# A change to a kernel

A Trainium2 kernel in raw Bass for eight cores. Each change is traced through the code before it is run; then its result is given, and at the end why.

## The inputs

From the reference program:

~~~python
D_MODEL = 1024
BATCH = 8
SEQ = 8192
DEPTH = 1
DEC_BATCH = 16
DEC_SEQ = 32
PAST_LEN = 2048
CHUNK = 64
SGU_CHUNK = 128
N_SGU_HEADS = 4
SGU_WIDTH = D_MODEL // 2
SGU_HEAD_DIM = SGU_WIDTH // N_SGU_HEADS
N_CONV_GROUPS = 4
CONV_WIDTH = D_MODEL // 2
CONV_K = 3
MIX_WIDTH = SGU_WIDTH + CONV_WIDTH
IN_PROJ = 2 * SGU_WIDTH + 3 * CONV_WIDTH
N_MEM = 256
N_MEM_HEADS = 4
MEM_HEAD_DIM = D_MODEL // N_MEM_HEADS
D_FF = -(-8 * D_MODEL // (3 * 256)) * 256
ALPHA = (2.0 * DEPTH) ** 0.25
BETA = (8.0 * DEPTH) ** -0.25
LN_EPS = 1e-5
kernel_name = 'hybrid_sgu_shortconv_memxattn_step'
def setup_inputs(seed: int = 0) -> dict:
    key = jax.random.key(seed)
    ks = iter(jax.random.split(key, 40))
    nrm = lambda shape, scale: jax.random.normal(next(ks), shape, jnp.float32) * scale
    gain = lambda shape: 1.0 + nrm(shape, 0.01)
    L = DEPTH
    return {
        'x_prompt': nrm((BATCH, SEQ, D_MODEL), 1.0),
        'x_sample': nrm((DEC_BATCH, DEC_SEQ, D_MODEL), 1.0),
        'cache_mem_k': nrm((L, DEC_BATCH, N_MEM, N_MEM_HEADS, MEM_HEAD_DIM), 1.0),
        'cache_mem_v': nrm((L, DEC_BATCH, N_MEM, N_MEM_HEADS, MEM_HEAD_DIM), BETA),
        'state_conv': nrm((L, DEC_BATCH, CONV_K - 1, CONV_WIDTH), 1.0),
        'mem_prompt': nrm((BATCH, N_MEM, D_MODEL), 1.0),
        'w_in': nrm((L, D_MODEL, IN_PROJ), D_MODEL ** -0.5),
        'sgu_ln_g': gain((L, N_SGU_HEADS, SGU_HEAD_DIM)),
        'sgu_ln_b': nrm((L, N_SGU_HEADS, SGU_HEAD_DIM), 0.01),
        'w_s': nrm((L, N_SGU_HEADS, SGU_CHUNK, SGU_CHUNK), SGU_CHUNK ** -0.5),
        'b_s': gain((L, N_SGU_HEADS, SGU_CHUNK)),
        'w_conv': nrm((L, CONV_K, CONV_WIDTH), CONV_K ** -0.5),
        'w_out': nrm((L, MIX_WIDTH, D_MODEL), BETA * MIX_WIDTH ** -0.5),
        'ln_mix_g': gain((L, D_MODEL)),
        'ln_mix_b': nrm((L, D_MODEL), 0.01),
        'w_q': nrm((L, D_MODEL, D_MODEL), D_MODEL ** -0.5),
        'w_mem_k': nrm((L, D_MODEL, D_MODEL), D_MODEL ** -0.5),
        'w_mem_v': nrm((L, D_MODEL, D_MODEL), BETA * D_MODEL ** -0.5),
        'w_mem_o': nrm((L, D_MODEL, D_MODEL), BETA * D_MODEL ** -0.5),
        'ln_mem_g': gain((L, D_MODEL)),
        'ln_mem_b': nrm((L, D_MODEL), 0.01),
        'w_gate': nrm((L, D_MODEL, D_FF), D_MODEL ** -0.5),
        'w_up': nrm((L, D_MODEL, D_FF), D_MODEL ** -0.5),
        'w_down': nrm((L, D_FF, D_MODEL), BETA * D_FF ** -0.5),
        'ln_ffn_g': gain((L, D_MODEL)),
        'ln_ffn_b': nrm((L, D_MODEL), 0.01),
    }
~~~

## The kernel

This version passes the check below. Parts that the changes do not touch are left out, as marked.

~~~python
import contextlib
import numpy as np
import concourse.bass as bass
import concourse.mybir as mybir
from concourse.bass_utils import run_bass_kernel_spmd
F32 = mybir.dt.float32
BF16 = mybir.dt.bfloat16
FP16 = mybir.dt.float16
AF = mybir.ActivationFunctionType
ALU = mybir.AluOpType
AX = mybir.AxisListType
D = 1024
# ... lines 13 to 15 left out
NCORES = 8
# ... lines 17 to 47 left out
        self.dma = stream is not None
# ... lines 49 to 51 left out
        self.size = size
# ... lines 53 to 60 left out
class Sched:
# ... lines 62 to 71 left out
    def op(self, eng, fn, cost, key, reads=(), writes=(), dwrites=(), dma=None, size=0):
# ... lines 73 to 89 left out
        if dma is not None and dma in self.stream_last:
# ... lines 91 to 234 left out
    def emit(self, final_wait_eng="sync"):
# ... lines 236 to 266 left out
        with contextlib.ExitStack() as st:
            sems = {e: st.enter_context(nc.semaphore("s_" + e)) for e in COMPUTE}
            dsems = {s: st.enter_context(nc.semaphore("d_" + s)) for s in self.stream_cnt}
# ... lines 270 to 297 left out
def c_dve(n, psum=False):
    return ((146 if psum else 64) + n) / 960.0 + (0.0 if psum else 0.08)
def c_act(n, ptrs=0):
    return 0.162 + n * 0.000844 + 0.093 * ptrs
def c_pool(n):
    return 0.25 + 0.0021 * n
def c_pe(n, k=1):
    return k * max(0.058, 0.00042 * n)
def build(NT):
# ... lines 307 to 310 left out
    def din(name, shape, dt=F32):
        return nc.dram_tensor(name, shape, dt, kind="ExternalInput").ap()
    def dout(name, shape, dt=F32):
        return nc.dram_tensor(name, shape, dt, kind="ExternalOutput").ap()
# ... lines 315 to 330 left out
    w_mo = din("w_mem_o", [D, D])
# ... lines 332 to 338 left out
    mk_o = dout("mem_k_prompt", [256, D])
    mv_o = dout("mem_v_prompt", [256, D])
# ... lines 341 to 349 left out
    midx = {n: i for i, n in enumerate(mnames)}
    wscM = nc.dram_tensor("wscM", [len(mnames), 128, 2048], BF16, kind="Internal").ap()
# ... lines 352 to 354 left out
    with contextlib.ExitStack() as st:
        def T(name, shape, dt):
            return st.enter_context(nc.sbuf_tensor(name, shape, dt))
        RM = 5
        RF = 4
        mring = [T("mring%d" % i, [128, 2048], BF16) for i in range(RM)]
        fring = [T("fring%d" % i, [128, 2048], FP16) for i in range(RF)]
        stg = T("stg", [128, 3840], F32)
        xres = [T("xres%d" % i, [128, 4, D], F32) for i in range(2)]
        xT = T("xT", [128, 8, 512], BF16)
        mixT = T("mixT", [128, 8, 512], BF16)
# ... lines 366 to 368 left out
        x2T = T("x2T", [128, 8, 512], FP16)
# ... lines 370 to 372 left out
        vb = T("vb", [128, 4, 512], BF16)
        xin = T("xin", [128, 512], F32)
        acc = T("acc", [128, 512], F32)
        tb = T("tb", [128, 512], F32)
# ... lines 377 to 388 left out
        identb = T("identb", [128, 128], BF16)
        identh = T("identh", [128, 128], FP16)
# ... lines 391 to 408 left out
        S = Sched(nc, 8)
        B = {}
        def buf(name):
            if name not in B:
                B[name] = Buf(name)
            return B[name]
        def bufs(*names):
            return [buf(n) for n in names]
        def alias(new, old):
            ops = []
            for o in old:
                ops.extend(o.writers)
                ops.extend(o.readers)
                ops.extend(o.prev)
            for n in new:
                n.readers.extend(ops)
        KEY = [0.0]
        SPAN = [0.0, 1.0, 0.0, 1.0]
        def span(base, length, total):
            SPAN[0], SPAN[1], SPAN[2], SPAN[3] = base, length, 0.0, total
            KEY[0] = base
        def op(eng, fn, cost, reads=(), writes=(), dwrites=(), dma=None, size=0, dk=0.0):
            if eng == "tensor":
                SPAN[2] += cost
                KEY[0] = SPAN[0] + SPAN[1] * min(1.0, SPAN[2] / SPAN[3])
            return S.op(eng, fn, cost, KEY[0] + dk, reads, writes, dwrites, dma, size)
        def ld(fn, reads, writes, stream, size, dk=-0.04, dwrites=()):
            return op("sync", fn, 0.07, reads, writes, dwrites, stream, size, dk)
        nleases = {"F": 0, "M": 0}
        def lease(kind):
            nleases[kind] += 1
            return Lease(kind, nleases[kind] - 1)
        def bk(L):
            return banks[L.bank]
# ... lines 443 to 459 left out
        def gl(fn, writes, stream, size=1000):
# ... lines 461 to 478 left out
        L = lease("M")
# ... lines 480 to 483 left out
        L = lease("M")
# ... lines 485 to 490 left out
        L = lease("M")
# ... lines 492 to 500 left out
        L = lease("M")
        def f(e, L=L):
            for h in range(4):
                e.matmul(bk(L)[:, h * 128:(h + 1) * 128], lhsT=cx[0][:, h * 128:(h + 1) * 128], rhs=tb[:, h * 128:(h + 1) * 128],
                         start=(h == 0), stop=False, skip_group_check=True)
            return e.matmul(bk(L)[:, :], lhsT=sg[1][0:1, 0:128], rhs=sg[0][0:1, :], start=False, stop=True, skip_group_check=True)
        op("tensor", f, 2.0, reads=bufs("cx0", "tb", "sg0", "sg1"), writes=[L])
        op("vector", lambda e, L=L: e.tensor_copy(out=Bsb[:].rearrange("p h i -> p (h i)"), in_=bk(L)[:]), 0.7, reads=[L], writes=bufs("Bsb"))
        L = lease("M")
        def f(e, L=L):
            for h in range(4):
                e.matmul(bk(L)[:, h * 64:(h + 1) * 64], lhsT=cx[0][0:64, h * 128:(h + 1) * 128], rhs=acc[0:64, h * 64:(h + 1) * 64],
                         start=(h == 0), stop=False, skip_group_check=True)
            return e.matmul(bk(L)[:, 0:256], lhsT=sg[1][0:1, 0:128], rhs=sg[1][0:1, 128:384], start=False, stop=True, skip_group_check=True)
        op("tensor", f, 2.0, reads=bufs("cx0", "acc", "sg1", "sg1x"), writes=[L])
        op("vector", lambda e, L=L: e.tensor_copy(out=Bss[:].rearrange("p h i -> p (h i)"), in_=bk(L)[:, 0:256]), 0.5, reads=[L], writes=bufs("Bss"))
        alias(bufs("cxh0"), bufs("cx0"))
# ... lines 518 to 523 stand in the diff
        def stage(src, a):
            i = sctr[0] % 5
            sctr[0] += 1
            ap, bl = stg_slots[i]
            view = ap[:, 0:a * src.shape[2]].rearrange("p (a n) -> p a n", a=a)
            ld(lambda e: e.dma_start(out=view, in_=src), (), bl, "sl%d" % i, a * src.shape[2] * 512)
            return view, bl
        def cast(dst, src, reads, dwrites, n=1024, scale=None):
# ... lines 532 to 540 stand in the diff
        for k in range(2):
            msrc["v%d" % k] = [krows(w_in, k * 512 + j * 256, 2, 512, 512) for j in range(2)]
            for n in range(2):
                for nm, w in (("o", w_out), ("mk", w_mk), ("mv", w_mv), ("q", w_q)):
                    msrc["%s%d%d" % (nm, n, k)] = [krows(w, k * 512 + j * 256, 2, n * 512, 512) for j in range(2)]
        for m in range(4):
# ... lines 547 to 558 stand in the diff
                for j in range(2):
# ... lines 560 to 573 stand in the diff
            nb = src.shape[1] // 128
            def f(e):
                v = bk(L)[:].bitcast(dt)
                for c in range(nb):
                    r = e.transpose(v[:, c * SP:(c + 1) * SP], src[:, c * 128:(c + 1) * 128], idt[0:SP, 0:SP])
                return r
            op("tensor", f, nb * 0.056, reads=(sbuf_ if isinstance(sbuf_, list) else [sbuf_]) + [ib], writes=[L])
            op("scalar", lambda e: e.activation(out=dst, in_=bk(L)[:].bitcast(dt)[:, 0:nb * SP].rearrange("p (c t) -> p c t", c=nb),
                                                func=AF.Copy), c_act(nb * SP), reads=[L], writes=dbufs)
        xctr = [0]
        def nx16():
            i = xctr[0] % NX16
            xctr[0] += 1
            return x16[i], buf("x16_%d" % i)
        hflat = hT[:].rearrange("p k t -> p (k t)").bitcast(BF16)
        xflat = Xb[:].rearrange("p k t -> p (k t)").bitcast(BF16)
        x2flat = x2T[:].rearrange("p k t -> p (k t)").bitcast(BF16)
        memT = Tb[:].rearrange("p a k t -> p (a k t)").bitcast(BF16)[:, 0:2048].rearrange("p (k t) -> p k t", k=8)
        KT = x2flat[:, 0:2048].rearrange("p (k t) -> p k t", k=8)
        VT = x2flat[:, 2048:4096].rearrange("p (k t) -> p k t", k=8)
        WqT = hflat[:, 0:8192].rearrange("p (k t) -> p k t", k=8)
# ... lines 595 to 609 stand in the diff
                            v = bk(L)[:].bitcast(BF16)
                            for d2 in range(2):
                                for r in range(4):
                                    d = dp * 2 + d2
                                    x = e.transpose(v[:, (d2 * 4 + r) * 128:(d2 * 4 + r + 1) * 128],
                                                    t[:, r * 512 + d * 128:r * 512 + (d + 1) * 128], identb[:])
                            return x
                        op("tensor", f, 0.5, reads=[b, buf("identb")], writes=[L])
                        op("scalar", lambda e, L=L, dh=dh, dp=dp, rh=rh: e.activation(
# ... lines 619 to 636 stand in the diff
                for r in range(4):
                    L = lease("M")
                    def f(e, L=L, r=r):
                        if w == 0:
                            for hh in range(2):
                                for dc in range(2):
                                    x = e.matmul(bk(L)[:, hh * 256:(hh + 1) * 256],
                                                 lhsT=WqT[:, (n * 2 + hh) * 2 + dc, (kh * 4 + r) * 128:(kh * 4 + r + 1) * 128],
                                                 rhs=KT[:, (n * 2 + hh) * 2 + dc, :], start=(hh == 0 and dc == 0), stop=(dc == 1),
                                                 skip_group_check=True)
                        else:
                            h = kh * 2 + r // 2
                            mc = r % 2
# ... lines 650 to 653 left out
                    op("tensor", f, 0.43, reads=bufs(*(("WqT", "KT0", "KT1") if w == 0 else ("wmo", "VT0", "VT1"))), writes=[L])
                    cctr[0] += 1
                    dstp = pc[pi][:, r * 512:(r + 1) * 512]
                    if cctr[0] % 2:
                        op("scalar", lambda e, L=L, dstp=dstp: e.activation(out=dstp, in_=bk(L)[:], func=AF.Copy), c_act(512),
                           reads=[L], dwrites=bufs("pc%d" % pi))
                    else:
# ... lines 661 to 690 stand in the diff
                        ap, b = fold(w, n, kh)
                        nme = "%s%d%d" % ("ag"[w], n, kh)
                        ld(lambda e, ap=ap, nme=nme: e.dma_start(out=wscM[midx[nme]], in_=ap), [b], bufs("W" + nme),
                           "pc%d" % ((pctr[0] - 1) % 2), 524288)
# ... lines 695 to 722 stand in the diff
            alias([buf(n) for n in hbufs()], bufs("WqT", "pc0"))
            alias([buf("X_%d" % p) for p in range(6)], bufs("pc1"))
            alias([buf("x2_%d_%d" % (k, s)) for k in range(2) for s in range(4)], bufs("KT0", "KT1", "VT0", "VT1"))
            alias(bufs("T1", "T2", "T4"), bufs("memT0", "memT1"))
            alias([buf("fr%d" % i) for i in range(RF)], bufs("wmo"))
        def hbufs():
            return ["h%d%d_%d" % (F, t, p) for F in range(2) for t in range(2) for p in range(6)]
# ... lines 730 to 743 left out
        def fload(src, names):
            ap, nm = fslot()
# ... lines 746 to 748 left out
            dst = ap[:, 0:n]
            if len(src.shape) == 3:
                dst = dst.rearrange("p (a n) -> p a n", a=src.shape[1])
            ld(lambda e: e.dma_start(out=dst, in_=src), bufs(*names), bufs(nm), nm, n * 256)
            return ap, buf(nm)
        def ffirst(units, n, dram, name):
            ap, nm = fslot()
            for src, a, dst, scale in units:
                v, bl = stage(src, a)
# ... lines 758 to 760 left out
        def gpiece(p, F, kh, first):
# ... lines 762 to 768 left out
            for mat, w in ((0, w_gate), (1, w_up)):
                src = krows(w, kh * 512, 4, F * 1408 + p * 256, n)
# ... lines 771 to 773 left out
        def dpiece(kh, nh, cg, first):
# ... lines 775 to 781 left out
            for c in range(0, nk, 2):
                a = min(2, nk - c)
                src = krows(w_down, (kh * 11 + cg * 4 + c) * 128, a, nh * 512, 512)
# ... lines 785 to 787 left out
        def sum_unit(kind, a, b, key):
# ... lines 789 to 806 left out
            def tt(d, x, y, o, rd, wr):
                op("vector", lambda e: e.tensor_tensor(out=v[:, d, :], in0=v[:, x, :], in1=v[:, y, :], op=o), 0.45, reads=rd, writes=wr)
            b0, b1, b2, b3 = [buf("su%d_%d" % (i, q)) for q in range(4)]
# ... lines 810 to 824 left out
        def ctx(pos):
            c = Ctx()
            c.smp, c.SP, c.ns, c.last = False, 128, 4, pos == NPOS - 1
            c.xr, c.xrn = xres[pos % 2], "xr%d" % (pos % 2)
            c.xT, c.xTn, c.mixT, c.mxn, c.vb, c.vbn, c.x2T, c.x2n = xT, "xT", mixT, "mx", vb, "vb", x2T, "x2"
# ... lines 830 to 837 stand in the diff
        CS.xT, CS.xTn = m3[:, 0:512].rearrange("p (k t) -> p k t", k=8), "xTS"
        CS.mixT, CS.mxn = m3[:, 512:1024].rearrange("p (k t) -> p k t", k=8), "mxS"
        PTs = [CS.mixT, m3[:, 1024:1536].rearrange("p (k t) -> p k t", k=8)]
        CS.vb, CS.vbn = m3[:, 1536:2048].rearrange("p (s d) -> p s d", s=1), "vbS"
        m4 = mring[4][:].bitcast(FP16)
        CS.x2T, CS.x2n = m4[:, 0:512].rearrange("p (k t) -> p k t", k=8), "x2S"
        hS = m4[:, 512:1920].rearrange("p (k t) -> p k t", k=22)
        DS = Bss[:].rearrange("p h i -> p (h i)").bitcast(FP16)[:, 0:256].rearrange("p (k t) -> p k t", k=4)
        CS.rows = xs
        CS.col = 4
        def xrb(c, s):
            return bufs("%s_%d_0" % (c.xrn, s), "%s_%d_1" % (c.xrn, s))
        def ln_stats(li, c, s, n):
# ... lines 851 to 857 stand in the diff
            m = mvl[li]
            bm, br, bn = bufs("mvl%d_%d" % (li, i), "rsl%d_%d" % (li, i), "nml%d_%d" % (li, i))
            op("vector", lambda e: e.bn_aggr(out=m[0:SP, i, 0:2], in_=stl[li][0:SP, i, :]), 0.2, reads=bufs("stl%d_%d" % (li, i)), writes=[bm])
            op("vector", lambda e: e.tensor_scalar(out=m[0:SP, i, 2:3], in0=m[0:SP, i, 1:2], scalar1=EPS, scalar2=None, op0=ALU.add), 0.16,
               reads=[bm], writes=[br])
            op("gpsimd", lambda e: e.tensor_tensor(out=m[0:SP, i, 3:4], in0=m[0:SP, i, 2:3], in1=mhalf[0:SP, 0:1], op=ALU.pow), 1.2,
               reads=[br, buf("mhalf")], writes=[br])
            if li < 2:
                op("vector", lambda e: e.scalar_tensor_tensor(out=xv, in0=xv, scalar=m[0:SP, i, 0:1], in1=lng[li][0:SP, :],
                                                              op0=ALU.subtract, op1=ALU.mult), 1.4,
                   reads=bx + [bm] + bufs("lng%d" % li), writes=bx)
# ... lines 869 to 881 stand in the diff
            op("scalar", lambda e: e.activation(out=xv, in_=xv, func=AF.Identity, scale=m[0:SP, i, 3:4], bias=m[0:SP, i, 4:5]),
               c_act(1024, 2), reads=bx + [br, bn], writes=bx)
            op("gpsimd", lambda e: e.tensor_tensor(out=xv, in0=xv, in1=lng[li][0:SP, :], op=ALU.mult), c_pool(1024),
               reads=bx + bufs("lng%d" % li), writes=bx)
            op("gpsimd", lambda e: e.tensor_tensor(out=xv, in0=xv, in1=lnb[li][0:SP, :], op=ALU.add), c_pool(1024),
               reads=bx + bufs("lnb%d" % li), writes=bx)
        def resid_ln(L, c, s, n, li):
            x = c.xr[0:c.SP, s, n * 512:(n + 1) * 512]
            bx = bufs("%s_%d_%d" % (c.xrn, s, n))
# ... lines 891 to 893 left out
        def proj(names, c, s, n, li):
            L = lease("M")
            SP = c.SP
            for j, (t, b) in enumerate(names):
                def f(e, t=t, j=j):
                    for k in range(4):
                        r = e.matmul(bk(L)[0:SP, :], lhsT=c.mixT[:, j * 4 + k, s * SP:(s + 1) * SP], rhs=t[:, k * 512:(k + 1) * 512],
                                     start=(j == 0 and k == 0), stop=(j == 1 and k == 3))
                    return r
# ... lines 903 to 905 left out
        def softmax(L, SP, mask, dst, db):
# ... lines 907 to 922 left out
            tr8(P[0:SP, :], bp, SP, identb, buf("identb"), dst, db, "M", BF16)
        def front(c):
            smp, SP, ns = c.smp, c.SP, c.ns
            subs = range(ns)
            Tn = SP * ns
            for s in subs:
# ... lines 929 to 939 stand in the diff
                   xrb(c, s), "%s_%d" % (c.xrn, s), 524288, dk=0.2)
            def xb(s):
                return bufs("%s_%d" % (c.xTn, s))
            xall = [buf("%s_%d" % (c.xTn, s)) for s in subs]
            pv = yield ["v0", "v1"]
            for s in subs:
                L = lease("M")
                for j in range(2):
                    def f(e, L=L, s=s, j=j):
                        for k in range(4):
                            r = e.matmul(bk(L)[0:SP, :], lhsT=c.xT[:, j * 4 + k, s * SP:(s + 1) * SP], rhs=pv[j][0][:, k * 512:(k + 1) * 512],
                                         start=(j == 0 and k == 0), stop=(j == 1 and k == 3))
                        return r
# ... lines 953 to 966 left out
                def f(e, L=L, s=s, R4=R4, out=None):
                    for h in range(4):
                        hs = slice(h * 128, (h + 1) * 128)
                        r = e.activation(out=c.vb[0:SP, s, hs] if out is None else out[0:SP, hs], in_=bk(L)[0:SP, hs], func=AF.Identity,
                                         scale=R4[0:SP, 1, h:h + 1], bias=R4[0:SP, 2, h:h + 1])
                    return r
# ... lines 973 to 989 left out
                    def f(e, L=L, j=j):
                        for k in range(j * 4, j * 4 + 4):
                            r = e.matmul(bk(L)[:, 0:Tn], lhsT=tm[:, k * 256 + off:k * 256 + off + 128], rhs=c.xT[:, k, 0:Tn],
                                         start=(k == 0), stop=(k == 7))
                        return r
# ... lines 995 to 1022 left out
                def f(e, L=L, m=m):
                    for s in subs:
                        r = e.matmul(bk(L)[:, s * SP:(s + 1) * SP], lhsT=c.vb[0:SP, s, m * 128:(m + 1) * 128], rhs=WT[0:SP, m, :],
                                     start=(s == 0), stop=True, skip_group_check=True)
                    return r
# ... lines 1028 to 1038 left out
            if smp or c.last:
                nr = 4 if smp else 2
                src = halo_s if smp else halo_p
                L = lease("M")
                op("tensor", lambda e, L=L: [e.transpose(bk(L)[0:nr, m * 128:(m + 1) * 128], src[:, m, 0:nr], identf[:]) for m in range(4)][-1],
                   0.5, reads=[buf(("halos%d" if smp else "halo%d") % m) for m in range(4)] + bufs("identf"), writes=[L])
                op("scalar", lambda e, L=L: e.activation(out=xin[0:nr, :], in_=bk(L)[0:nr, :], func=AF.Copy), c_act(512), reads=[L], writes=bufs("xin"))
                ld(lambda e: e.dma_start(out=cvs_o if smp else cvp_o, in_=xin[0:nr, :]), bufs("xin"), (), "ocv", 4096)
            for n in range(2):
                po = yield ["o%d0" % n, "o%d1" % n]
# ... lines 1049 to 1055 stand in the diff
                got = [mload(n) for n in want[0]]
                assert all(w == want[0] for w in want)
                want = [next_or_none(g, got) for g in gens]
        def next_or_none(g, got):
            try:
                return g.send(got)
# ... lines 1062 to 1067 stand in the diff
                    L = lease("M")
                    for j in range(2):
                        def f(e, L=L, s=s, j=j, pa=pa):
                            for k in range(4):
                                r = e.matmul(bk(L)[:, :], lhsT=c.xT[:, j * 4 + k, s * 128:(s + 1) * 128], rhs=pa[j][0][:, k * 512:(k + 1) * 512],
                                             start=(j == 0 and k == 0), stop=(j == 1 and k == 3))
                            return r
# ... lines 1075 to 1080 stand in the diff
                    proj(pg, c, s, n, 1)
                    if n == 1:
                        ln_tail(1, c, s)
        def finish(c, s, dst):
            ln_tail(2, c, s)
            ld(lambda e: e.dma_start(out=dst, in_=c.xr[0:c.SP, s, :]), xrb(c, s), (), "y%s_%d" % (c.xrn, s), 524288, dk=0.5)
# ... lines 1087 to 1100 left out
        def ffn(c):
# ... lines 1102 to 1139 left out
                        def f(e, L=L, ft=ft, base=base, ks=ks, ms=ms, mat=mat, R=R, fresh=fresh, nf=nf):
                            for fi in range(nf):
                                for k in range(4):
                                    o = base + k * ks + mat * ms + fi * 128
                                    r = e.matmul(bk(L)[:, fi * 256:(fi + 1) * 256], lhsT=ft[:, o:o + 128], rhs=R[:, k, :],
                                                 start=(fresh and fi == 0 and k == 0), stop=(k == 3), skip_group_check=True)
                            return r
# ... lines 1147 to 1185 left out
            def resid(L, s, n, first):
                x = c.xr[:, s, n * 512:(n + 1) * 512]
                bx = bufs("%s_%d_%d" % (c.xrn, s, n))
# ... lines 1189 to 1194 left out
            dst = yp[c.pos * 512:(c.pos + 1) * 512, :]
# ... lines 1196 to 1207 left out
                        def f(e, L=Ls[j], ft=ft, opnd=opnd, nc_=nc_, cg=cg, fresh=fresh):
                            for c in range(nc_):
                                r = e.matmul(bk(L)[:], lhsT=opnd[c][0], rhs=ft[:, c * 512:(c + 1) * 512],
                                             start=(fresh and cg == 0 and c == 0), stop=(cg == 2 and c == nc_ - 1), skip_group_check=True)
                            return r
# ... lines 1213 to 1251 left out
        def gated(Lg, Lu, w, dst, hb, shape=None):
# ... lines 1253 to 1263 left out
        def ffn_plain(c, cs, first):
            x2b = [[buf("x2_%d_%d" % (k, s)) for s in range(4)] for k in range(2)]
            for p in range(6):
# ... lines 1267 to 1270 left out
                for F in range(2):
                    L = {}
                    for kh in range(2):
# ... lines 1274 to 1278 left out
                                def f(e, L=L[(mat, fi)], ft=ft, kh=kh, o=mat * n + fi * 128, n=n):
                                    for k in range(4):
                                        r = e.matmul(bk(L)[:], lhsT=ft[:, k * 2 * n + o:k * 2 * n + o + 128], rhs=x2T[:, kh * 4 + k, :],
                                                     start=(kh == 0 and k == 0), stop=(kh == 1 and k == 3))
                                    return r
                                op("tensor", f, c_pe(512, 4), reads=[bf] + x2b[kh], writes=[L[(mat, fi)]])
                        if cs is not None:
                            def f(e, ft=ft, F=F, kh=kh, n=n, nf=nf, Ls=Ls):
                                for mat in range(2):
                                    for fi in range(nf):
                                        c0 = ((mat * 2 + F) * nf + fi) * 64
                                        for k in range(4):
                                            o = k * 2 * n + mat * n + fi * 128
                                            r = e.matmul(bk(Ls)[:, c0:c0 + 64], lhsT=ft[:, o:o + 128], rhs=cs.x2T[:, kh * 4 + k, :],
                                                         start=(F == 0 and kh == 0 and mat == 0 and fi == 0 and k == 0), stop=(k == 3),
                                                         skip_group_check=True)
# ... lines 1295 to 1301 left out
            dst = yp[c.pos * 512:(c.pos + 1) * 512, :]
# ... lines 1303 to 1311 left out
                            def f(e, L=Lt[s], ft=ft, kh=kh, cg=cg, nk=nk, s=s):
                                for k in range(nk):
                                    r = e.matmul(bk(L)[:], lhsT=hT[:, kh * 11 + cg * 4 + k, s * 128:(s + 1) * 128], rhs=ft[:, k * 512:(k + 1) * 512],
                                                 start=(kh == 0 and cg == 0 and k == 0), stop=(kh == 1 and cg == 2 and k == nk - 1))
                                return r
# ... lines 1317 to 1319 left out
                            def f(e, L=Ls, ft=ft, kh=kh, cg=cg, nk=nk):
                                for k in range(nk):
                                    r = e.matmul(bk(L)[0:64, :], lhsT=hS[:, kh * 11 + cg * 4 + k, :], rhs=ft[:, k * 512:(k + 1) * 512],
                                                 start=(kh == 0 and cg == 0 and k == 0), stop=(kh == 1 and cg == 2 and k == nk - 1))
                                return r
# ... lines 1325 to 1327 left out
                if cs is not None:
                    resid_ln(Ls, cs, 0, nh, 2)
            for s in range(4):
                finish(c, s, dst[s * 128:(s + 1) * 128, :])
            if cs is not None:
                finish(cs, 0, ys)
# ... lines 1334 to 1345 stand in the diff
        xts = [buf("X_%d" % p) for p in range(6)] + bufs("T1", "T2", "T4")
        alias(bufs("frX", "frT"), xts + bufs("pc1", "memT0", "memT1"))
        for pos in range(NPOS):
            if pos < NPLAIN:
                span(pos, 1.0, 114.0 + (45.0 if pos == 0 else 0.0))
                ffn_plain(C[pos], CS if pos == 0 else None, pos == 0)
            else:
                span(pos, 1.0, FW)
# ... lines 1354 to 1360 stand in the diff
            if pos == NPLAIN - 1:
                alias([buf(nm) for ap, nm in stg_f], [buf("su%d" % i) for i in range(3)] + [buf("su%d_%d" % (i, q)) for i in range(3) for q in range(4)])
                alias(xts, bufs("frX", "frT"))
                alias([buf("sn%d" % i) for i in range(6)], [])
# ... lines 1365 to 1372 stand in the diff
                alias(bufs("mr4"), bufs("x2S_0_0", "x2S_1_0") + [buf("hS_%d" % p) for p in range(6)])
                MS[0] = [0, 1, 2, 3, 4]
                mctr[0] = 0
        S.plan()
        S.emit()
# ... lines 1378 to 1414 left out
def run(inputs, NT):
# ... lines 1416 to 1418 left out
    R = res.results
    y_prompt = np.stack([R[c]["y_prompt"] for c in range(NCORES)]).reshape(NCORES, NT * 512, D)
    y_sample = np.concatenate([R[c]["y_sample"].reshape(2, 32, D) for c in range(NCORES)], axis=0)
    mk = np.stack([R[c]["mem_k_prompt"].reshape(256, 4, 256) for c in range(NCORES)])[None]
    mv = np.stack([R[c]["mem_v_prompt"].reshape(256, 4, 256) for c in range(NCORES)])[None]
# ... lines 1424 to 1427 left out
    return tuple(np.ascontiguousarray(o.astype(np.float32)) for o in outs)
def kernel(**inputs):
    return run(inputs, 16)
~~~

## The check

Each version is built for the chip and then run in the instruction-level simulator with its race detector on. The run must end, and the outputs must be finite and agree with the reference within bounds. A version can fail by a data race, a semaphore race, a deadlock, NaN or inf, wrong values, a read of memory that it has not written, or a refusal by the build. The simulator fills memory that was never written with NaN and refuses most reads of bytes that still belong to an earlier tile.

## Change 1, to the kernel above

~~~diff
--- before.py
+++ after.py
@@ -518,6 +518,7 @@
         alias(bufs("cxh1"), bufs("cx1"))
         sctr = [0]
         cctr = [0]
+        CDK = -0.4
         stg_slots = [(stg[:, 0:1024], bufs("in0")), (stg[:, 1024:2048], bufs("in1"))]
         for i in range(3):
             stg_slots.append((snaps[i][:], bufs("sn%d" % (2 * i), "sn%d" % (2 * i + 1))))
@@ -532,9 +533,9 @@
             cctr[0] += 1
             if cctr[0] % 2 or scale is not None:
                 sc = 1.0 if scale is None else scale
-                op("scalar", lambda e: e.activation(out=dst, in_=src, func=AF.Copy, scale=sc), c_act(n), reads=reads, dwrites=dwrites)
+                op("scalar", lambda e: e.activation(out=dst, in_=src, func=AF.Copy, scale=sc), c_act(n), reads=reads, dwrites=dwrites, dk=CDK)
             else:
-                op("vector", lambda e: e.tensor_copy(out=dst, in_=src), c_dve(n), reads=reads, dwrites=dwrites)
+                op("vector", lambda e: e.tensor_copy(out=dst, in_=src), c_dve(n), reads=reads, dwrites=dwrites, dk=CDK)
         def krows(w, r0, nk, c0, n):
             return w[r0:r0 + nk * 128, c0:c0 + n].rearrange("(k p) n -> p k n", p=128)
         msrc = {}
@@ -547,12 +548,13 @@
             msrc["x%d" % m] = [krows(w_in, 0, 8, 2048 + m * 128, 128), krows(w_in, 0, 8, 1536 + m * 128, 128)]
             msrc["b%d" % m] = [krows(w_in, 0, 8, 1024 + m * 128, 128), krows(w_in, 0, 8, m * 128, 128)]
         mctr = [0]
-        MS = [[0, 1, 3]]
+        MS = [[0, 1, 3, 5]]
+        MAP = [r[:] for r in mring] + [stg[:, 2048:3072].bitcast(BF16)]
         have = set()
         def mload(name):
             i = MS[0][mctr[0] % len(MS[0])]
             mctr[0] += 1
-            t = mring[i]
+            t = MAP[i]
             b = buf("mr%d" % i)
             if name in msrc and name not in have:
                 have.add(name)
@@ -560,14 +562,14 @@
                     wide = name[0] in "xb"
                     v, bl = stage(msrc[name][j], 8 if wide else 2)
                     if wide:
-                        dst = t[:].rearrange("p (k n) -> p k n", n=256)[:, :, j * 128:(j + 1) * 128]
+                        dst = t.rearrange("p (k n) -> p k n", n=256)[:, :, j * 128:(j + 1) * 128]
                     else:
                         dst = t[:, j * 1024:(j + 1) * 1024].rearrange("p (a n) -> p a n", a=2)
                     cast(dst, v, bl, [b])
                 if name in midx:
-                    ld(lambda e: e.dma_start(out=wscM[midx[name]], in_=t[:]), [b], bufs("W" + name), "mw%d" % i, 524288, dk=0.3)
+                    ld(lambda e: e.dma_start(out=wscM[midx[name]], in_=t), [b], bufs("W" + name), "mw%d" % i, 524288, dk=0.3)
             else:
-                ld(lambda e: e.dma_start(out=t[:], in_=wscM[midx[name]]), bufs("W" + name), [b], "mr%d" % i, 524288)
+                ld(lambda e: e.dma_start(out=t, in_=wscM[midx[name]]), bufs("W" + name), [b], "mr%d" % i, 524288)
             return t, b
         def tr8(src, sbuf_, SP, idt, ib, dst, dbufs, kind, dt):
             L = lease(kind)
@@ -595,15 +597,53 @@
         pc = [hflat[:, 8192:10240], xflat[:, 0:2048]]
         def wmo(c):
             return fring[c // 2][:].bitcast(BF16)[:, (c % 2) * 1024:(c % 2 + 1) * 1024]
-        def memory():
+        def mem_rows():
             for mc in range(2):
                 v, bl = stage(memp[mc * 128:(mc + 1) * 128, :].rearrange("(a p) n -> p a n", a=1), 1)
                 xx, bx = nx16()
                 cast(xx.rearrange("p (a n) -> p a n", a=1), v, bl, [bx])
                 tr8(xx, bx, 128, identb, buf("identb"), memT[:, :, mc * 128:(mc + 1) * 128], bufs("memT%d" % mc), "M", BF16)
+        def memory():
+            qS = CS.vb[:, 0, :].rearrange("p (k t) -> p k t", k=8)
+            for c in range(8):
+                v, bl = stage(w_mo[c * 128:(c + 1) * 128, :].rearrange("(a p) n -> p a n", a=1), 1)
+                cast(wmo(c).rearrange("p (a n) -> p a n", a=1), v, bl, bufs("wmo"))
+            for wi, (nm, dst, b_d, out) in enumerate((("mk", KT, "KT", mk_o), ("mv", VT, "VT", mv_o))):
+                xx = [nx16() for mc in range(2)]
+                for n in range(2):
+                    t0, b0 = mload("%s%d0" % (nm, n))
+                    t1, b1 = mload("%s%d1" % (nm, n))
+                    for mc in range(2):
+                        L = lease("M")
+                        for tt, bb, k0 in ((t0, b0, 0), (t1, b1, 4)):
+                            def f(e, L=L, tt=tt, k0=k0, mc=mc):
+                                for k in range(4):
+                                    r = e.matmul(bk(L)[:], lhsT=memT[:, k0 + k, mc * 128:(mc + 1) * 128],
+                                                 rhs=tt[:, k * 512:(k + 1) * 512], start=(k0 + k == 0), stop=(k0 + k == 7))
+                                return r
+                            op("tensor", f, c_pe(512, 4), reads=[bb, buf("memT%d" % mc)], writes=[L])
+                        ot, bo = ((acc, "acc"), (tb, "tb"))[mc]
+                        op("scalar", lambda e, L=L, ot=ot: e.activation(out=ot[:], in_=bk(L)[:], func=AF.Copy), c_act(512),
+                           reads=[L], writes=bufs(bo))
+                        ld(lambda e, ot=ot, mc=mc, n=n, out=out: e.dma_start(
+                            out=out[mc * 128:(mc + 1) * 128, n * 512:(n + 1) * 512], in_=ot[:]), bufs(bo), (), "okv%d" % mc, 262144)
+                        op("vector", lambda e, L=L, x=xx[mc][0], n=n: e.tensor_copy(out=x[:, n * 512:(n + 1) * 512], in_=bk(L)[:]),
+                           c_dve(512, True), reads=[L], dwrites=[xx[mc][1]])
+                for mc in range(2):
+                    tr8(xx[mc][0], xx[mc][1], 128, identb, buf("identb"), dst[:, :, mc * 128:(mc + 1) * 128],
+                        bufs("%s%d" % (b_d, mc)), "M", BF16)
+            Lq = lease("M")
             for rh in range(2):
                 for dh in range(2):
                     t, b = mload("q%d%d" % (dh, rh))
+                    def f(e, t=t, rh=rh, dh=dh):
+                        for d in range(4):
+                            for r in range(4):
+                                x = e.matmul(bk(Lq)[:, (dh * 4 + d) * 64:(dh * 4 + d + 1) * 64], lhsT=t[:, r * 512 + d * 128:r * 512 + (d + 1) * 128],
+                                             rhs=CS.xT[:, rh * 4 + r, 0:64], start=(rh == 0 and dh == 0 and d == 0 and r == 0),
+                                             stop=(rh == 1 and r == 3), skip_group_check=True)
+                        return x
+                    op("tensor", f, 16 * 0.06, reads=[b] + bufs("xTS_0"), writes=[Lq])
                     for dp in range(2):
                         L = lease("M")
                         def f(e, L=L, t=t, dp=dp):
@@ -619,18 +659,20 @@
                             out=WqT[:, dh * 4 + dp * 2:dh * 4 + dp * 2 + 2, rh * 512:(rh + 1) * 512],
                             in_=bk(L)[:].bitcast(BF16).rearrange("p (d r) -> p d r", d=2), func=AF.Copy, scale=1.0 / 16.0),
                            c_act(1024), reads=[L], dwrites=bufs("WqT"))
-            for c in range(8):
-                v, bl = stage(w_mo[c * 128:(c + 1) * 128, :].rearrange("(a p) n -> p a n", a=1), 1)
-                cast(wmo(c).rearrange("p (a n) -> p a n", a=1), v, bl, bufs("wmo"))
+            op("scalar", lambda e: e.activation(out=qS, in_=bk(Lq)[:].rearrange("p (k t) -> p k t", k=8), func=AF.Copy, scale=1.0 / 16.0),
+               c_act(512), reads=[Lq], writes=bufs("vbS_0"))
             pctr = [0]
             def load_kv(q, wi):
                 src = (ck, cv)[wi][q - 1]
-                dst, b_d = ((KT, "KT"), (VT, "VT"))[wi]
+                got = []
                 for mc in range(2):
                     v, bl = stage(src[mc * 128:(mc + 1) * 128, :].rearrange("(a p) n -> p a n", a=1), 1)
                     x1_, bx = nx16()
                     cast(x1_.rearrange("p (a n) -> p a n", a=1), v, bl, [bx])
-                    tr8(x1_, bx, 128, identb, buf("identb"), dst[:, :, mc * 128:(mc + 1) * 128], bufs("%s%d" % (b_d, mc)), "M", BF16)
+                    got.append((x1_, bx))
+                    if wi == 0:
+                        tr8(x1_, bx, 128, identb, buf("identb"), KT[:, :, mc * 128:(mc + 1) * 128], bufs("KT%d" % mc), "M", BF16)
+                return got
             def fold(w, n, kh):
                 pi = pctr[0] % 2
                 pctr[0] += 1
@@ -661,30 +703,6 @@
                         op("vector", lambda e, L=L, dstp=dstp: e.tensor_copy(out=dstp, in_=bk(L)[:]), c_dve(512, True),
                            reads=[L], dwrites=bufs("pc%d" % pi))
                 return pc[pi], buf("pc%d" % pi)
-            for wi, (nm, dst, b_d, out) in enumerate((("mk", KT, "KT", mk_o), ("mv", VT, "VT", mv_o))):
-                xx = [nx16() for mc in range(2)]
-                for n in range(2):
-                    t0, b0 = mload("%s%d0" % (nm, n))
-                    t1, b1 = mload("%s%d1" % (nm, n))
-                    for mc in range(2):
-                        L = lease("M")
-                        for tt, bb, k0 in ((t0, b0, 0), (t1, b1, 4)):
-                            def f(e, L=L, tt=tt, k0=k0, mc=mc):
-                                for k in range(4):
-                                    r = e.matmul(bk(L)[:], lhsT=memT[:, k0 + k, mc * 128:(mc + 1) * 128],
-                                                 rhs=tt[:, k * 512:(k + 1) * 512], start=(k0 + k == 0), stop=(k0 + k == 7))
-                                return r
-                            op("tensor", f, c_pe(512, 4), reads=[bb, buf("memT%d" % mc)], writes=[L])
-                        ot, bo = ((acc, "acc"), (tb, "tb"))[mc]
-                        op("scalar", lambda e, L=L, ot=ot: e.activation(out=ot[:], in_=bk(L)[:], func=AF.Copy), c_act(512),
-                           reads=[L], writes=bufs(bo))
-                        ld(lambda e, ot=ot, mc=mc, n=n, out=out: e.dma_start(
-                            out=out[mc * 128:(mc + 1) * 128, n * 512:(n + 1) * 512], in_=ot[:]), bufs(bo), (), "okv%d" % mc, 262144)
-                        op("vector", lambda e, L=L, x=xx[mc][0], n=n: e.tensor_copy(out=x[:, n * 512:(n + 1) * 512], in_=bk(L)[:]),
-                           c_dve(512, True), reads=[L], dwrites=[xx[mc][1]])
-                for mc in range(2):
-                    tr8(xx[mc][0], xx[mc][1], 128, identb, buf("identb"), dst[:, :, mc * 128:(mc + 1) * 128],
-                        bufs("%s%d" % (b_d, mc)), "M", BF16)
             for w in range(2):
                 for n in range(2):
                     for kh in range(2):
@@ -695,28 +713,35 @@
             for q in (1, 2):
                 load_kv(q, 0)
                 for n in range(2):
-                    pa = [fold(0, n, kh) for kh in range(2)]
                     L = lease("M")
-                    for j in range(2):
-                        def f(e, L=L, j=j, pa=pa):
-                            for k in range(4):
-                                r = e.matmul(bk(L)[0:64, :], lhsT=CS.xT[:, j * 4 + k, 0:64], rhs=pa[j][0][:, k * 512:(k + 1) * 512],
-                                             start=(j == 0 and k == 0), stop=(j == 1 and k == 3))
-                            return r
-                        op("tensor", f, c_pe(512, 4), reads=[pa[j][1], buf("xTS_0")], writes=[L])
+                    def f(e, L=L, n=n):
+                        for hh in range(2):
+                            for dc in range(2):
+                                k = (n * 2 + hh) * 2 + dc
+                                r = e.matmul(bk(L)[0:64, hh * 256:(hh + 1) * 256], lhsT=qS[:, k, :], rhs=KT[:, k, :],
+                                             start=(hh == 0 and dc == 0), stop=(dc == 1), skip_group_check=True)
+                        return r
+                    op("tensor", f, 0.43, reads=bufs("vbS_0", "KT0", "KT1"), writes=[L])
                     softmax(L, 64, q - 1, PTs[q - 1][:, n * 4:(n + 1) * 4, :], [buf("mxS_%d_%d" % (n * 4 + k, q - 1)) for k in range(4)])
+            Lo = lease("M")
+            for q in (1, 2):
+                got = load_kv(q, 1)
+                for mc in range(2):
+                    def f(e, x=got[mc][0], mc=mc, q=q):
+                        for d in range(8):
+                            r = e.matmul(bk(Lo)[:, d * 64:(d + 1) * 64], lhsT=x[:, d * 128:(d + 1) * 128], rhs=PTs[q - 1][:, (d // 2) * 2 + mc, :],
+                                         start=(q == 1 and mc == 0 and d == 0), stop=(q == 2 and mc == 1), skip_group_check=True)
+                        return r
+                    op("tensor", f, 8 * 0.06, reads=[got[mc][1]] + [buf("mxS_%d_%d" % (h * 2 + mc, q - 1)) for h in range(4)], writes=[Lo])
+            op("scalar", lambda e: e.activation(out=CS.xT, in_=bk(Lo)[:].rearrange("p (k t) -> p k t", k=8), func=AF.Copy),
+               c_act(512), reads=[Lo], writes=bufs("xTS_0"))
             Ln = [lease("M") for n in range(2)]
-            for q in (1, 2):
-                load_kv(q, 1)
-                for n in range(2):
-                    for j in range(2):
-                        ap, b = fold(1, n, j)
-                        def f(e, L=Ln[n], j=j, ap=ap, q=q):
-                            for k in range(4):
-                                r = e.matmul(bk(L)[0:64, :], lhsT=PTs[q - 1][:, j * 4 + k, :], rhs=ap[:, k * 512:(k + 1) * 512],
-                                             start=(q == 1 and j == 0 and k == 0), stop=(q == 2 and j == 1 and k == 3))
-                            return r
-                        op("tensor", f, c_pe(512, 4), reads=[b] + [buf("mxS_%d_%d" % (j * 4 + k, q - 1)) for k in range(4)], writes=[Ln[n]])
+            for n in range(2):
+                def f(e, L=Ln[n], n=n):
+                    for d in range(8):
+                        r = e.matmul(bk(L)[0:64, :], lhsT=CS.xT[:, d, 0:64], rhs=wmo(d)[:, n * 512:(n + 1) * 512], start=(d == 0), stop=(d == 7))
+                    return r
+                op("tensor", f, c_pe(512, 8), reads=bufs("xTS_0", "wmo"), writes=[Ln[n]])
             for n in range(2):
                 resid_ln(Ln[n], CS, 0, n, 1)
             ln_tail(1, CS, 0)
@@ -830,8 +855,10 @@
             c.rows = xp[pos * 512:(pos + 1) * 512, :]
             c.col = 0
             c.pos = pos
+            c.late = False
             return c
         CS = Ctx()
+        CS.late = False
         CS.smp, CS.SP, CS.ns, CS.last = True, 64, 1, False
         CS.xr, CS.xrn = mring[2][:].bitcast(F32).rearrange("p (s d) -> p s d", s=1), "xrS"
         m3 = lng[2][:].bitcast(BF16)
@@ -851,7 +878,18 @@
             i = c.col + s
             op("vector", lambda e: e.bn_stats(out=stl[li][0:c.SP, i, n * 6:(n + 1) * 6], in_=c.xr[0:c.SP, s, n * 512:(n + 1) * 512]),
                c_dve(512), reads=bufs("%s_%d_%d" % (c.xrn, s, n)), dwrites=bufs("stl%d_%d" % (li, i)))
-        def ln_tail(li, c, s):
+        def ln_out(li, c, s):
+            SP = c.SP
+            xv = c.xr[0:SP, s, :]
+            bx = xrb(c, s)
+            xx, bxx = nx16()
+            dt, idt, ib = ((BF16, identb, "identb"), (FP16, identh, "identh"))[li]
+            x6 = xx[0:SP, :].bitcast(dt)
+            op("scalar", lambda e: e.activation(out=x6, in_=xv, func=AF.Copy), c_act(1024), reads=bx, writes=[bxx])
+            dst = (c.xT, c.x2T)[li][:, :, s * SP:(s + 1) * SP]
+            db = bufs("%s_%d" % (c.xTn, s)) if li == 0 else bufs("%s_0_%d" % (c.x2n, s), "%s_1_%d" % (c.x2n, s))
+            tr8(x6, bxx, SP, idt, buf(ib), dst, db, "M", dt)
+        def ln_tail(li, c, s, defer=False):
             SP, i = c.SP, c.col + s
             xv = c.xr[0:SP, s, :]
             bx = xrb(c, s)
@@ -869,13 +907,8 @@
                 op("vector", lambda e: e.scalar_tensor_tensor(out=xv, in0=xv, scalar=m[0:SP, i, 3:4], in1=lnb[li][0:SP, :],
                                                               op0=ALU.mult, op1=ALU.add), 1.38,
                    reads=bx + [br] + bufs("lnb%d" % li), writes=bx)
-                xx, bxx = nx16()
-                dt, idt, ib = ((BF16, identb, "identb"), (FP16, identh, "identh"))[li]
-                x6 = xx[0:SP, :].bitcast(dt)
-                op("scalar", lambda e: e.activation(out=x6, in_=xv, func=AF.Copy), c_act(1024), reads=bx, writes=[bxx])
-                dst = (c.xT, c.x2T)[li][:, :, s * SP:(s + 1) * SP]
-                db = bufs("%s_%d" % (c.xTn, s)) if li == 0 else bufs("%s_0_%d" % (c.x2n, s), "%s_1_%d" % (c.x2n, s))
-                tr8(x6, bxx, SP, idt, buf(ib), dst, db, "M", dt)
+                if not defer:
+                    ln_out(li, c, s)
                 return
             op("vector", lambda e: e.tensor_scalar(out=m[0:SP, i, 4:5], in0=m[0:SP, i, 0:1], scalar1=-1.0, scalar2=m[0:SP, i, 3:4],
                                                    op0=ALU.mult, op1=ALU.mult), 0.2, reads=[bm, br], writes=[bn])
@@ -929,11 +962,14 @@
                 if smp:
                     xx, bx = nx16()
                     bx = [bx]
+                elif c.pos < 2:
+                    i = c.pos * 4 + s
+                    xx, bx = fring[i // 2][:].bitcast(BF16)[:, (i % 2) * 1024:(i % 2 + 1) * 1024], bufs("frx%d" % i)
                 else:
                     xx = (Pbt[:], xin[:].bitcast(BF16), tb[:].bitcast(BF16), acc[:].bitcast(BF16))[s]
                     bx = bufs(*(("P0", "P1"), ("xin",), ("tb",), ("acc",))[s])
                 op("gpsimd", lambda e, s=s, xx=xx: e.dma_start(out=xx[0:SP, :], in_=c.rows[s * SP:(s + 1) * SP, :]), 0.55,
-                   writes=bx, dma="xc%d" % (4 if smp else s), size=524288 if not smp else 262144, dk=-0.4)
+                   writes=bx, dma="xc%d" % (8 if smp else c.pos * 4 + s if c.pos < 2 else s), size=524288 if not smp else 262144, dk=-0.4)
                 tr8(xx[0:SP, :], bx, SP, identb, buf("identb"), c.xT[:, :, s * SP:(s + 1) * SP], bufs("%s_%d" % (c.xTn, s)), "M", BF16)
             for s in subs:
                 ld(lambda e, s=s: e.dma_start(out=c.xr[0:SP, s, :], in_=c.rows[s * SP:(s + 1) * SP, :]), (),
@@ -1049,7 +1085,7 @@
                 for s in subs:
                     proj(po, c, s, n, 0)
             for s in subs:
-                ln_tail(0, c, s)
+                ln_tail(0, c, s, c.late)
         def co_run(gens):
             want = [next(g) for g in gens]
             while want[0] is not None:
@@ -1062,6 +1098,9 @@
             except StopIteration:
                 return None
         def attention(c):
+            scores(c)
+            output(c)
+        def scores(c):
             for n in range(2):
                 pa = [mload("a%d%d" % (n, k)) for k in range(2)]
                 for s in range(4):
@@ -1075,6 +1114,7 @@
                         op("tensor", f, c_pe(512, 4), reads=[pa[j][1]] + bufs("%s_%d" % (c.xTn, s)), writes=[L])
                     softmax(L, 128, None, c.mixT[:, n * 4:(n + 1) * 4, s * 128:(s + 1) * 128],
                             [buf("%s_%d_%d" % (c.mxn, n * 4 + k, s)) for k in range(4)])
+        def output(c):
             for n in range(2):
                 pg = [mload("g%d%d" % (n, k)) for k in range(2)]
                 for s in range(4):
@@ -1334,12 +1374,27 @@
         LEAD = 0.2
         MW, FW = 78.0, 100.0
         NPLAIN = min(3, NPOS)
-        span(-2.6, 2.3, 190.0)
+        PW = 225.0
+        M1A = -0.3
+        span(-2.6, 2.3, PW)
         C = [ctx(p) for p in range(NPOS)]
-        co_run([front(C[0]), front(CS)])
+        C1 = C[1]
+        C1.late = True
+        C1.xT, C1.xTn = hflat[:, 0:4096].rearrange("p (k t) -> p k t", k=8), "xT1"
+        C1.vb, C1.vbn = hflat[:, 4096:6144].rearrange("p (s d) -> p s d", s=4), "vb1"
+        C1.mixT, C1.mxn = x2flat[:, 0:4096].rearrange("p (k t) -> p k t", k=8), "mx1"
+        mem_rows()
+        co_run([front(C[0]), front(CS), front(C1)])
+        alias(bufs("WqT", "pc0"), bufs(*["%s_%d" % (n, s) for n in ("xT1", "vb1") for s in range(4)]))
+        alias(bufs("KT0", "KT1", "VT0", "VT1"), [buf("mx1_%d_%d" % (k, s)) for k in range(8) for s in range(4)])
+        alias(bufs("wmo"), bufs(*["frx%d" % i for i in range(8)]))
+        C1.xT, C1.xTn, C1.mixT, C1.mxn = xT, "xT", mixT, "mx"
         memory()
         S.fhold = nleases["M"]
-        attention(C[0])
+        scores(C[0])
+        for s in range(4):
+            ln_out(0, C1, s)
+        output(C[0])
         S.mfree = nleases["M"]
         alias(bufs("lng2"), bufs("xTS_0", "vbS_0") + [buf("mxS_%d_%d" % (k, q)) for k in range(8) for q in range(2)])
         ln_consts(2)
@@ -1354,7 +1409,9 @@
                 ffn(C[pos])
             if pos == 0:
                 S.fbig = nleases["F"]
-                alias(bufs("su0", "su1", "su2"), bufs("in0", "in1"))
+                alias(bufs("su0", "su1", "su2"), bufs("in0", "in1", "mr5"))
+                MS[0] = [0, 1, 3]
+                mctr[0] = 0
                 units = [("g", p, k) for p in range(6) for k in range(4)] + [("d", 0, k) for k in range(11)]
                 for n, u in enumerate(units):
                     sum_unit(u[0], u[1], u[2], 1.0 + 1.8 * n / len(units))
@@ -1365,8 +1422,11 @@
                 FS[0] = fbase + stg_f
                 fctr[0] = 0
             if pos + 1 < NPOS:
-                span(pos - LEAD, 1.0, MW)
-                co_run([front(C[pos + 1])])
+                if pos > 0:
+                    span(pos - LEAD, 1.0, MW)
+                    co_run([front(C[pos + 1])])
+                else:
+                    span(M1A, 0.8, 32.0)
                 attention(C[pos + 1])
             if pos == 0:
                 alias(bufs("mr2"), xrb(CS, 0))
~~~

### Trace

1. Hunks, in order.
 - CDK: casts get a key offset of -0.4.
 - mload: MS becomes [0,1,3,5]; slot 5 is `stg[:, 2048:3072].bitcast(BF16)`, buffer mr5, streams mr5/mw5.
 - mem_rows is split from memory. memory moves the wmo staging and the mk/mv projections to its front, adds lease Lq and qS (on vbS), then KT scores, Lo, CS.xT, Ln.
 - Ctx gains `late`. ln_out is split from ln_tail.
 - front: for pos 0 and 1, x rows land in fring (frx0..7), streams xc0..xc8.
 - attention is split into scores and output.
 - Driver: C1 gets its own xT, vb and mixT views in hflat and x2flat, front(C1) joins co_run, three aliases are added, then C1.xT and C1.mixT are set back. C1's separate front pass is dropped. mr5 is aliased to su0..2 and MS becomes [0,1,3].

2. CDK changes only a scheduling key. Casts still declare reads `bl` and dwrites `[b]`. Closed by those arguments.

3. Does slot 5 fit? stg has 3840 fp32 columns. in0 is 0:1024, in1 is 1024:2048, and mr5 is 2048:3072, which is 2048 bf16 per partition, the same as an mring tile. The trips run 0,1,3,5,0. MAP has six entries, so index 5 is in range. Use of stg by the left-out setup lines is not visible. The su buffers wait through `alias(bufs("su0", "su1", "su2"), bufs("in0", "in1", "mr5"))`, and MS then drops 5 before attention(C1). How the sub-buffers su0_0 and so on chain to su0 is left out.

4. memory(), operand shapes. Lq: trip rh=0, dh=0, d=0 writes columns 0:64 with start=True. The last trip, dh=1, d=3, writes 448:512. The bank's bits are cleared once only, at r=0 of the first trip, and each other 64-column range overwrites first and then adds, as the PSUM page of the Trainium skill states. rh=1 accumulates onto rh=0. qS is [128,8,64] and matches 512 columns; vbS is 512 wide.

5. KT scores: `lhsT=qS[:, k, :]` gives 64 rows and rhs is 256 columns, so hh=1 ends at 512. One start, at hh=0 and dc=0. Lo: lhsT is 128 columns of a value row tile and rhs is `PTs[q-1][:, (d//2)*2+mc, :]`, 64 wide. Start comes once; q=1/mc=1 and q=2 add. softmax masks per q, so the sum over q mixes the two samples as before. Ln contracts CS.xT over 8 chunks with wmo(d). The xTS_0 rewrite waits for Lq's read, which is declared. This section closes arithmetically.

6. x16 slots: `xx = [nx16() for mc in range(2)]` and `got` hold two slots at a time, and Buf tracking covers reuse. wmo lies on fring, and `alias(bufs("wmo"), bufs(*["frx%d" ...]))` precedes memory(). KT/VT waits on mx1, and WqT and pc0 on xT1 and vb1. mem_rows writes memT in Tb, which front(C1) does not name in the printed lines. The names match.

7. The view switch. Before co_run: `C1.xT ... = hflat[:, 0:4096]`, `C1.mixT ... = x2flat[:, 0:4096]`. After co_run: `C1.xT, C1.xTn, C1.mixT, C1.mxn = xT, "xT", mixT, "mx"`. Question: when do front(C1)'s instructions read these attributes?
 - Dependency names are taken at the call: `bufs("%s_%d" % (c.xTn, s))` gives xT1_s.
 - tr8's destination is also taken at the call: `c.xT[:, :, s * SP:(s + 1) * SP]` is an argument, so C1's transposed rows go to hflat.
 - The matmul body is `def f(e, L=L, s=s, j=j): ... lhsT=c.xT[:, j * 4 + k, ...]`. `c` is not bound as a default and the attribute is looked up when f runs.
 
8. When does f run? It needs an engine `e` and `bk(L)`, that is `banks[L.bank]`. The semaphores are made inside emit, and `S.plan()` and `S.emit()` are the last driver calls. Bodies run at emit, after the switch back. So every front(C1) matmul reads the shared xT, which holds C0's rows, while its declared reads say xT1. The u, x and b products (`rhs=c.xT[:, k, 0:Tn]`) and proj (`lhsT=c.mixT[...]`) have the same late lookup. C1.vb is not reset, so its late lookup stays consistent.

9. Consequence for values: position 1 computes its mixing from position 0's activations. Its residual rows in xres[1] are right, but what is added to them is not. The 512 rows of y_prompt for position 1 come out finite and wrong.

10. Is there also unordered access? First, xT: C1's reads are undeclared against C0's ln_out writes. C0's last projection needs weight o11 in a slot of the ring of four, whose previous load must have been read by all three fronts. C1's matmul therefore appears to precede C0's ln_out through that release. C1's proj reads of mixT come before C0's softmax writes too, since KT is aliased to mx1, whose declared readers include C1's proj. These seem ordered indirectly.

11. Next, mixT writes. The instructions that fill `c.mixT` in front are in the left-out lines. The style of the printed front is late lookup (`out=c.vb[0:SP, s, hs]` inside f). If the mixT writes follow it, C1's results land in the shared mixT under the name mx1, while C0's proj reads those same bytes under mx. C0's proj waits on C0's own write, not on C1's later write of the same slice. C1's m=0 write may also destroy C0's m=0 slice before the o00 weights arrive. Nothing orders C1's m=3 write against C0's proj reads: two engines, the same SBUF bytes, no wait.

12. If those writes bound their destination at the call instead, they would go to x2flat and the wrong values of step 9 would remain.

13. Rest: ln_out(0, C1, s) after scores(C[0]) uses C1.xT = xT on purpose, and its WAR is declared on xT_s. output(C[0]) and the later scores(C1) share mixT under mx names. co_run's assertion holds, as the three fronts yield the same lists.

14. Weighing. A failure is close to certain: the views are swapped back before the deferred bodies look them up, so declared buffers and touched bytes disagree. The wrong values of position 1 are certain but are seen only at the end. The mixT conflict between C1's writes and C0's projections would be met during the run, so it is ranked first, with the one uncertainty that its write line is left out. Forecast: a data race, with wrong values as the alternative.

Verdict before the run: it fails with a data race (chance of passing: 4 in 100).

### Result

The version failed with a data race.

~~~text
RaceCondition: Single-core race (core 0)
WRITE(mixT) without proper synchronization with prior op READ(mixT) which is PE instruction #614, but this WRITE is only synchronized with PE instructions through #606.
Prior Instruction I-759 :  PE Matmult out=[dt.float32@bank0_set:[[512, 128], [1, 512]]] in=[dt.bfloat16@stg_set+5632:[[7680, 128], [1, 512]], dt.bfloat16@mixT_set+3584:[[4096, 128], [1, 128]]] start_tensor_calc=False stop_tensor_calc=True tile_size=(128, 128) tile_position=(0, 0)  update:S[s_tensor]++1
Current Instruction I-24912 : DVE TensorTensor out=[dt.bfloat16@mixT_set+3584:[[4096, 128], [1, 512]]] in=[dt.float32@bank4_set:[[512, 128], [1, 512]], dt.float32@acc_set:[[512, 128], [1, 512]]] op=AluOpType.mult  update:S[s_vector]++1
~~~

## Trying a fix

Steps 8 and 11 found it. `mixT_set+3584` is slice 7, since 7 * 512 = 3584: position 1's DVE TensorTensor writes there through the view switched back, synchronized only through PE #606, while PE #614 still reads. The front pass needs a context that keeps its views.

~~~diff
--- before.py
+++ after.py
@@ -1379,5 +1379,5 @@
         span(-2.6, 2.3, PW)
         C = [ctx(p) for p in range(NPOS)]
-        C1 = C[1]
+        C1 = ctx(1)
         C1.late = True
         C1.xT, C1.xTn = hflat[:, 0:4096].rearrange("p (k t) -> p k t", k=8), "xT1"
@@ -1389,5 +1389,5 @@
         alias(bufs("KT0", "KT1", "VT0", "VT1"), [buf("mx1_%d_%d" % (k, s)) for k in range(8) for s in range(4)])
         alias(bufs("wmo"), bufs(*["frx%d" % i for i in range(8)]))
-        C1.xT, C1.xTn, C1.mixT, C1.mxn = xT, "xT", mixT, "mx"
+        C1 = C[1]
         memory()
         S.fhold = nleases["M"]
~~~

The deferred bodies of `front(C1)` now hold a context whose `xT` stays in `hflat` and `mixT` in `x2flat`, matching the declared xT1 and mx1. The later `ln_out`, scores and output use `C[1]`, which keeps the shared tiles; both contexts share `xres[1]` and its names. No memory or instruction is added. The risks are an attribute that a left-out line of `front` may set for later use, and a missing alias on the borrowed regions that the first fault hid. Chance of passing: 80 in 100.

The patched version passed the check.

The run confirms that a context whose views stay put for the emitted bodies clears the race; the patched version was not run on a chip. The patch cures the fault: `C[1]` holds the shared tiles, the object that `front` used keeps its own, so names and bytes agree. It adds no order and gives up no part of the change. The two hunks were tested only together. The forecast's two risks did not show in the check.

## Why change 1 failed

The rule comes from the code: a body that looks up `c.xT` or `c.mixT` reads the view that the object holds at `S.emit()`, while its buffer names were fixed at the call. Before the change no printed line reset a context's views after `front`.

A chip has the same hazard: the Trainium skill's architecture page says engines synchronise only through semaphores. Position 1 would also read position 0's rows (not run).

The trace in hindsight. The forecast was right. Step 8 decided it, by placing the lookup at emit after the reset; step 11 then named C1's m=3 write against C0's projection reads, which fits the reported slice.

One overstatement: step 8's "every front(C1) matmul reads the shared xT" is false. The product with `lhsT=c.vb[0:SP, s, m * 128:(m + 1) * 128]` reads `vb`, and `proj` reads `mixT`. Step 1 is loose too: the rows of positions 0 and 1 use streams xc0 to xc7, and xc8 is the sample front's.

Step 11 rested on a left-out write line, and the message settles it: the write lands in `mixT`, so step 12's alternative falls. Step 10's indirect orderings stay open. Step 9's wrong values were not seen in a run; the patched version removes their cause.

To carry over. When a change rebinds a context's buffer views around code whose emitted bodies run later, check for each view whether it is looked up at the call or at emit, and whether the tracked name still covers those bytes.
